# A change to a kernel

A Trainium2 kernel in Tile for eight cores. Each change is traced through the code before it is run; then its result is given, and at the end why.

## The inputs

From the reference program:

~~~python
D_MODEL = 2048
BATCH = 1
SEQ = 512
DEPTH = 2
D_FOURIER = D_MODEL // 4
FOURIER_GROUP = 128
N_FOURIER_GROUPS = D_FOURIER // FOURIER_GROUP
D_DIFF = D_MODEL // 2
DIFF_HEAD_DIM = 128
DIFF_HALF_DIM = DIFF_HEAD_DIM // 2
N_DIFF_HEADS = D_DIFF // DIFF_HEAD_DIM
D_GMLP = D_MODEL - D_FOURIER - D_DIFF
GMLP_GROUP = 128
N_GMLP_GROUPS = D_GMLP // GMLP_GROUP
CHUNK = 128
SPLIT_SIZES = (D_FOURIER, D_FOURIER, D_DIFF, D_DIFF, D_DIFF, D_DIFF, D_GMLP, D_GMLP, D_GMLP)
D_IN = sum(SPLIT_SIZES)
N_BUCKETS = 32
MAX_DISTANCE = 128
Q_BLOCK = 128
EPS = 1e-6
kernel_name = "hybrid_fourier_diffattn_sgu_encoder"
_drawn_inputs = setup_float32
def setup_float32(seed: int = 0) -> dict:
    key = jax.random.key(0)
    ks = jax.random.split(key, 13)
    nrm = jax.random.normal
    x = nrm(ks[0], (BATCH, SEQ, D_MODEL), jnp.float32)
    w_in = nrm(ks[1], (DEPTH, D_MODEL, D_IN), jnp.float32) * D_MODEL ** -0.5
    pre_gain = 1.0 + 0.02 * nrm(ks[2], (DEPTH, D_MODEL), jnp.float32)
    post_gain = 1.0 + 0.02 * nrm(ks[3], (DEPTH, D_MODEL), jnp.float32)
    w_fourier = nrm(ks[4], (DEPTH, D_FOURIER, D_FOURIER), jnp.float32) * D_FOURIER ** -0.5
    lambda_qk = 0.1 * nrm(ks[5], (DEPTH, 4, DIFF_HALF_DIM), jnp.float32)
    diff_out_gain = 1.0 + 0.02 * nrm(ks[6], (DEPTH, D_DIFF), jnp.float32)
    sg_v_gain = 1.0 + 0.02 * nrm(ks[7], (DEPTH, D_GMLP), jnp.float32)
    w_spatial = nrm(ks[8], (DEPTH, N_GMLP_GROUPS, CHUNK, CHUNK), jnp.float32) * CHUNK ** -0.5
    b_spatial = 1.0 + 0.02 * nrm(ks[9], (DEPTH, N_GMLP_GROUPS, CHUNK), jnp.float32)
    w_out = nrm(ks[10], (DEPTH, D_MODEL, D_MODEL), jnp.float32) * D_MODEL ** -0.5
    rel_bias = 0.5 * nrm(ks[11], (N_BUCKETS, N_DIFF_HEADS), jnp.float32)
    return {"x": x, "w_in": w_in, "pre_gain": pre_gain, "post_gain": post_gain,
            "w_fourier": w_fourier, "lambda_qk": lambda_qk, "diff_out_gain": diff_out_gain,
            "sg_v_gain": sg_v_gain, "w_spatial": w_spatial, "b_spatial": b_spatial,
            "w_out": w_out, "rel_bias": rel_bias}
def setup_float32(seed=0):
    import zlib
    import numpy as np
    out = dict(_drawn_inputs(seed))
    spreads = {}
    factors = {}
    for name, (base, spread) in spreads.items():
        noise = np.random.default_rng([zlib.crc32(name.encode()), seed]).standard_normal(out[name].shape)
        drawn = base * np.exp(spread * noise) if base else spread * noise
        out[name] = __import__('jax').numpy.asarray(drawn.astype(out[name].dtype))
    for name, factor in factors.items():
        out[name] = (out[name] * factor).astype(out[name].dtype)
    return out
def setup_inputs():
    return {k: jnp.asarray(v).astype(jnp.bfloat16) for k, v in setup_float32(0).items()}
~~~

## The kernel

This version passes the check below. Parts that the changes do not touch are left out, as marked.

~~~python
import math
import numpy as np
# ... lines 3 to 8 stand in the diff
ALU = mybir.AluOpType
# ... lines 10 to 38 stand in the diff
    bf = ml_dtypes.bfloat16
    n = np.arange(128)
    ang = 2 * np.pi * ((n[:, None] * n[None, :]) % 128) / 128
    cg, sg = np.cos(ang), np.sin(ang)
    cs = [np.concatenate([cg[:, h * 64:h * 64 + 64], -sg[:, h * 64:h * 64 + 64]], 1) for h in range(2)]
    rel = np.arange(1024) - 511
    a = np.abs(rel)
    large = 8 + np.array([int(np.floor(8 * math.log2(max(v, 1) / 8) / 4 + 1e-9)) if v >= 8 else 0 for v in a])
    bucket = np.where(rel > 0, 16, 0) + np.where(a < 8, a, np.minimum(large, 15))
    onehot = np.zeros((128, 1024))
    onehot[bucket[:1023], np.arange(1023)] = 1.0
    kc = np.concatenate([np.eye(128), cs[0], cs[1]], 1).astype(bf)
    oh = onehot[:32].astype(bf)
    selb = np.zeros((24, 3, 128), np.float32)
    for n, w in enumerate((1.0, 2.0, 1.0)):
        selb[n::3, n] = w
    s = np.arange(512)
    sang = 2 * np.pi * ((s[:, None] * s[None, :]) % 512) / 512
    dft = np.concatenate([np.cos(sang[:128]), np.sin(sang[:128])], 1).astype(bf)
    own = np.kron(np.eye(4), np.ones((2, 2))).astype(np.float32)
    return kc, oh, dft, selb.reshape(24, 384).astype(bf), own.reshape(64)
def kernel(tc, ins, outs):
    nc = tc.nc
    kc_np, oh_np, dft_np, selb_np, own_np = _consts()
    kc_d = nc.inline_tensor(kc_np, name="kconst")
    oh_d = nc.inline_tensor(oh_np, name="ohconst")
    selb_d = nc.inline_tensor(selb_np, name="selbconst")
    own_d = nc.inline_tensor(own_np, name="ownconst")
    dft_d = nc.inline_tensor(dft_np, name="dftconst")
    pid = nc.sync.partition_id()
    gpid = nc.gpsimd.partition_id()
    x = ins["x"]
    w_in, w_out = ins["w_in"], ins["w_out"]
    with (
        tc.sbuf_pool(name="const", bufs=1) as cp,
        tc.sbuf_pool(name="work", bufs=2) as wp,
        tc.psum_pool(name="ps", bufs=1) as pp,
        tc.tile_pool(name="dram", bufs=1, space=bass.MemoryType.DRAM) as dp,
    ):
        def ct(shape, dt, name, tag=None, bufs=1):
            return cp.tile(shape, dt, name=name, tag=tag or name, bufs=bufs)
        def pmm(shape=(128, 512), dt=F32, tag="mm"):
            return pp.tile(list(shape), dt, name="p" + tag, tag=tag, bufs={"mm": 3, "lg": 2, "z": 2, "o": 1}[tag])
        kc = ct([128, 384], BF, "kc")
        stg = ct([16, 128], BF, "stg")
        nc.scalar.dma_start(out=kc[:], in_=kc_d[:, :])
        nc.scalar.dma_start(out=stg[:], in_=ins["pre_gain"][0].rearrange("(k p) -> k p", p=128))
        nc.scalar.preload_act_table_set("natural_log_exp_and_others")
        ident = kc[:, 0:128]
        xt = ct([128, 4, 2048], BF, "xt", tag="big")
        xv = x[0].rearrange("(t p) d -> p t d", p=128)
        for t in range(4):
            nc.sync.dma_start(out=xt[:, t, :], in_=xv[:, t, :])
        pid = nc.sync.partition_id()
        W, Wo = [], []
        for l in range(2):
            share = {"vu1": "wq0", "g21": "wtk0", "bg1": "wk0"}
            W.append({n: ct([128, 16, 256 if n == "tk" else 128], BF, f"w{n}{l}", tag=share.get(f"{n}{l}"))
                      for n in ("k", "tk", "q", "vu", "g2", "bg")})
            Wo.append(ct([128, 2, 8, 256], BF, f"wo{l}"))
# ... lines 99 to 103 left out
        def pace(d, n):
            if len(paced) >= n:
                behind(d, paced[-n])
            while hold:
                behind(d, hold.pop())
            paced.append(d)
        def load_cols(dst, l, col, n):
            v = w_in[l].rearrange("(t p) c -> p t c", p=128)
            m = (n // 64) * (1 + l)
            for h in range(m):
                k = slice(h * 16 // m, (h + 1) * 16 // m)
                pace(nc.sync.dma_start(out=dst[:, k, :], in_=v[:, k, bass.ds(col, n)]), 3 + l)
        def load_w(l, names):
            w = W[l]
            for n in names:
                if n in ("q", "k", "bg"):
                    load_cols(w[n], l, pid * 128 + {"q": 1024, "k": 2048, "bg": 4096}[n], 128)
                elif n == "tk":
                    v = w_in[l].rearrange("(t p) c -> p t c", p=128)
                    for h in range(2):
                        k = slice(h * 8, h * 8 + 8)
                        pace(nc.sync.dma_start(out=w[n][:, k, 0:128], in_=v[:, k, bass.ds(pid * 128 + 3072, 128)]), 3 + l)
                        pace(nc.sync.dma_start(out=w[n][:, k, 128:192], in_=v[:, k, bass.ds(pid * 64, 64)]), 3 + l)
                        pace(nc.sync.dma_start(out=w[n][:, k, 192:256], in_=v[:, k, bass.ds(pid * 64 + 5632, 64)]), 3 + l)
                elif n == "vu":
                    load_cols(w[n][:, :, 0:64], l, pid * 64 + 5120, 64)
                else:
                    load_cols(w[n][:, :, 0:64], l, pid * 64 + 512, 64)
                    load_cols(w[n][:, :, 64:128], l, pid * 64 + 6144, 64)
        def load_wo(l):
            o = w_out[l]
            col = bass.ds(pid * 256, 256)
# ... lines 136 to 145 left out
        pace(nc.sync.dma_start(out=xown[:], in_=xv[:, :, bass.ds(pid * 256, 256)]), 3)
# ... lines 147 to 150 left out
        oh = ct([32, 1024], BF, "oh", tag="fin")
# ... lines 152 to 193 left out
        ss0 = ct([128, 4], F32, "ss0")
        def sumsq(t, e):
            sq = W[1]["k" if e is nc.scalar else "tk"][:].rearrange("p k c -> p (k c)")[:, 0:2048]
            if e is nc.scalar:
                e.activation(sq, xt[:, t, :], ACT.Square, accum_out=ss0[:, t:t + 1])
            else:
                e.scalar_tensor_tensor(sq, xt[:, t, :], 1.0, xt[:, t, :], op0=ALU.mult, op1=ALU.mult, accum_out=ss0[:, t:t + 1])
        def prep_x(s):
            xp = []
            for b in range(4):
                ps = pmm((128, 4, 256), BF, tag="z" if b < 2 else "lg")
                for u in range(2):
                    for d in range(4):
                        dd = b * 4 + d
                        nc.tensor.transpose(ps[:, d, u * 128:(u + 1) * 128], xt[:, 2 * s + u, dd * 128:(dd + 1) * 128], ident)
                xp.append(ps)
            for b in range(4):
                for d in range(4):
                    dd = b * 4 + d
                    if b % 2 == 0:
                        nc.vector.tensor_scalar(xT[s][:, dd, :], xp[b][:, d, :], pv[:, dd:dd + 1], None, op0=ALU.mult)
                    else:
                        nc.scalar.activation(xT[s][:, dd, :], xp[b][:, d, :], ACT.Copy, scale=pv[:, dd:dd + 1])
        relbb = ct([32, 128], BF, "relbb")
        xss = ct([128, 512], F32, "xss")
        def coll(stream, outs_):
            return tc.collective(replica_groups=GROUPS, shared_outs=outs_, sems=len(outs_), stream=stream)
        def bc(cc, i, dst, src, pat="R p f -> S p R f"):
            inc = cc.remote_dma_broadcast_einops(dst, src, remote_sem=cc.sems[i], repeat=pat)
            cc.wait_inc(cc.sems[i], inc, acquire=[dst])
        ov = outs[0][0].rearrange("(t p) (r f) -> p t r f", p=128, r=8)
        qT, kT, v, a, vs, vg, vu, gt, uvg, sown, yg, tk = ({} for _ in range(12))
        for l in range(2):
            qT[l] = ct([128, 512], BF, f"qT{l}", tag="qT")
            kT[l] = ct([128, 512], BF, f"kT{l}", tag="kT")
            tk[l] = ct([128, 4, 256], BF, f"tk{l}", tag="tk")
            v[l], a[l], vs[l] = tk[l][:, :, 0:128], tk[l][:, :, 128:192], tk[l][:, :, 192:256]
            vg[l] = ct([128, 4, 64], BF, f"vg{l}", tag="vg")
            vu[l] = ct([128, 512], BF, f"vu{l}", tag="vu")
            gt[l] = ct([128, 2, 2, 256], BF, f"gt{l}", tag="gt")
            sown[l] = ct([128, 4], F32, f"sown{l}", tag="sown")
            uvg[l] = ct([128, 8, 512], BF, f"uvg{l}", tag="big")
            yg[l] = [[ct([128, 8, 256], BF, f"yg{l}{s}{h}", tag=f"yg{s}{h}") for h in range(2)] for s in range(2)]
        def feat(n, l, s, mid=None):
            ps = pmm((128, 256))
            for k in range(16):
                if mid and k in mid:
                    mid[k]()
                nc.tensor.matmul(ps[:], W[l][n][:, k, :], hT(l, k, s), start=(k == 0), stop=(k == 15))
            return ps
        def sl(s):
            return slice(s * 256, (s + 1) * 256)
        def p_k(l, s, mid=None):
            ps = feat("k", l, s, mid)
            nc.vector.tensor_tensor(kT[l][:, sl(s)], ps[:], rbc[l][:, sl(s)], op=ALU.mult)
        def p_q(l, s, mid=None):
            ps = feat("q", l, s, mid)
            nc.vector.scalar_tensor_tensor(qT[l][:, sl(s)], ps[:], 0.125, rbc[l][:, sl(s)], op0=ALU.mult, op1=ALU.mult)
        def p_tok(l, s):
            for t in (2 * s, 2 * s + 1):
                ps = pmm((128, 256))
                o = (t % 2) * 128
                for k in range(16):
                    nc.tensor.matmul(ps[:], hT(l, k, s)[:, o:o + 128], W[l]["tk"][:, k, :], start=(k == 0), stop=(k == 15))
                rt = rtok[l][:, t:t + 1]
                nc.vector.tensor_scalar(tk[l][:, t, :], ps[:], rt, None, op0=ALU.mult)
        def order(*e):
            r = tc.manual_schedule(engines={getattr(mybir.EngineType, n) for n in e})
            r.__enter__()
# ... lines 263 to 273 stand in the diff
        NM = 0.1315
        def feat_ops(n, l, s, deps):
            key = f"{n}{l}{s}"
            for h in range(2):
                def fn(h=h):
                    if h == 0:
                        psn(key)
                    for k in range(8 * h, 8 * h + 8):
                        nc.tensor.matmul(X[key][:], W[l][n][:, k, :], hT(l, k, s), start=(k == 0), stop=(k == 15))
                op(f"{key}.{h}", "PE", 8 * NM, deps + ([f"ld{n}"] if l and n != "k" else [] if l else [f"ld0{n}"]) if h == 0 else [f"{key}.0"], fn, alloc=[("mm", key)] if h == 0 else [])
            return key
        def q_ops(l, s):
            key = feat_ops("q", l, s, [f"hg{s}", f"ssp{s}"] if l else [])
            op(f"qev{l}{s}", "DVE", .34, [key + ".1"] + [f"rbc{s}" if l else f"rb0{s}"], lambda: nc.vector.scalar_tensor_tensor(
                qT[l][:, sl(s)], X[key][:], 0.125, rbc[l][:, sl(s)], op0=ALU.mult, op1=ALU.mult), free=[key])
        def k_ops(l, s):
            key = feat_ops("k", l, s, [f"hg{s}", f"ssp{s}"] if l else [])
            op(f"kev{l}{s}", "DVE", .34, [key + ".1", f"rbc{s}" if l else f"rb0{s}"], lambda: nc.vector.tensor_tensor(
                kT[l][:, sl(s)], X[key][:], rbc[l][:, sl(s)], op=ALU.mult), free=[key])
        def tok_ops(l, s):
            for t in (2 * s, 2 * s + 1):
                key = f"tok{l}{t}"
                for h in range(2):
                    def fn(h=h, key=key, o=(t % 2) * 128):
                        if h == 0:
                            psn(key)
                        for k in range(8 * h, 8 * h + 8):
                            nc.tensor.matmul(X[key][:], hT(l, k, s)[:, o:o + 128], W[l]["tk"][:, k, :], start=(k == 0), stop=(k == 15))
                    op(f"{key}.{h}", "PE", 8 * NM, ([f"hg{s}", f"rtp{s}", "ldtk"] if l else ["ld0tka"]) if h == 0 else [f"{key}.0"] + ([] if l else ["ld0tk"]), fn, alloc=[("mm", key)] if h == 0 else [])
                op(f"tkev{l}{t}", "DVE", .4, [key + ".1", f"rtok{s}" if l else f"rt0{s}"], lambda t=t, key=key: nc.vector.tensor_scalar(
                    tk[l][:, t, :], X[key][:], rtok[l][:, t:t + 1], None, op0=ALU.mult), free=[key])
        def vu_ops(l, s):
            L = f"{l}{s}"
            key = f"vu{L}"
            deps = [f"hg{s}", f"ssp{s}"] if l else []
            for h in range(2):
                def fn(h=h):
                    if h == 0:
                        psn(key, shape=(128, 128))
                    for k in range(8 * h, 8 * h + 8):
                        for u in range(2):
                            nc.tensor.matmul(X[key][64 * u:64 * u + 64, :], W[l]["vu"][:, k, 0:64], hT(l, k, s)[:, u * 128:(u + 1) * 128],
                                             start=(k == 0), stop=(k == 15))
                op(f"{key}.{h}", "PE", .55, deps + ["ldvu" if l else "ld0vu"] if h == 0 else [f"{key}.0"], fn, alloc=[("mm", key)] if h == 0 else [])
            def ev():
                for u in range(2):
                    ts = slice((2 * s + u) * 128, (2 * s + u + 1) * 128)
                    nc.vector.tensor_tensor(vu[l][64:128, ts], X[key][64 * u:64 * u + 64, :], rbc[l][64 * u:64 * u + 64, ts], op=ALU.mult)
            op("vuev" + L, "DVE", .42, [key + ".1", f"rbc{s}" if l else f"rb0{s}"], ev, free=[key])
            def vg_():
                for t in (2 * s, 2 * s + 1):
                    nc.vector.scalar_tensor_tensor(vg[l][:, t, :], vs[l][:, t, :], srs[l][:, t:t + 1], vgain[:, l, :], op0=ALU.mult, op1=ALU.mult)
            op("vg" + L, "DVE", .4, [f"vrs{l}", "ld0ws"], vg_)
        def vnorm_ops(l, s):
            def jv_():
                for t in (2 * s, 2 * s + 1):
                    jv = wp.tile([128, 64], BF, name="jv")
                    nc.vector.scalar_tensor_tensor(jv[:], vs[l][:, t, :], 1.0, vs[l][:, t, :], op0=ALU.mult, op1=ALU.mult, accum_out=sown[l][:, t:t + 1])
            op(f"jv{l}{s}", "DVE", .28, [f"tkev{l}{t}" for t in (2 * s, 2 * s + 1)], jv_)
        def vnorm2_ops(l):
# ... lines 334 to 337 left out
            op(f"vadd{l}", "DVE", .35, [f"sv{l}", "ld0ws"], vadd)
# ... lines 339 to 342 left out
        def gate_ops(l, s, h):
# ... lines 344 to 346 left out
            key = feat_ops(n, l, s, [f"hg{s}", f"ssp{s}"] if l else [])
            def ev():
                nc.vector.tensor_tensor(g, X[key][:], rbc[l][:, sl(s)], op=ALU.mult)
                X["xc" + L] = wp.tile([128, 256], F32, name="xc", tag="f5", bufs=3)
                nc.vector.tensor_scalar(X["xc" + L][:], g, -40.0, None, op0=ALU.max)
            op("gev" + L, "DVE", .67, [key + ".1"] + [f"rbc{s}" if l else f"rb0{s}"], ev, free=[key], alloc=[("xc", "xc" + L)])
# ... lines 353 to 358 left out
            op("gex" + L, "ACT", 1.2, ["gev" + L], ex, alloc=[("sg", "sg" + L)], free=["xc" + L])
# ... lines 360 to 363 left out
            op("gg" + L, "DVE", .53 if h == 0 else .2, ["gex" + L] + ([f"vuev{l}{s}"] if h == 0 else []), g2_, free=["sg" + L])
        def attn_ops(l, i):
# ... lines 366 to 374 left out
            op("qk" + L, "PE", .37, [f"qev{l}{s}"] + kd, qk_, alloc=[("lg", f"lg{L}0"), ("lg", f"lg{L}1")])
            for c in range(2):
                def ttr(c=c):
# ... lines 378 to 380 left out
                    nc.vector.tensor_tensor_reduce(nl[:, c, :], X[f"lg{L}{c}"][:], tb[:, 384 - 128 * i:896 - 128 * i], -1.0, 3e38, ALU.add, ALU.min, nm[:, c:c + 1])
                op(f"ttr{L}{c}", "DVE", .61, ["qk" + L, "tbl"] + ([f"ttr{L}0"] if c else []), ttr, free=[f"lg{L}{c}"], alloc=[] if c else [("nl", "nl" + L)])
# ... lines 383 to 387 left out
                op(f"ex{L}{c}", "ACT", .71, [f"ttr{L}{c}"] + ([f"ex{L}0"] if c else []), ex, alloc=[] if c else [("p", "p" + L)], free=["nl" + L] if c else [])
# ... lines 389 to 394 left out
            op("dg" + L, "DVE", .6, [f"ex{L}1", "lam"], dg_, alloc=[("dg", "dg" + L)])
# ... lines 396 to 401 left out
            op("wt" + L, "PE", .53, ["dg" + L], wt_, alloc=[("lg", "wt" + L)], free=["p" + L, "dg" + L])
# ... lines 403 to 405 left out
            op("wts" + L, "ACT", .48, ["wt" + L], wts_, alloc=[("wts", "wts" + L)], free=["wt" + L])
# ... lines 407 to 411 left out
            op("pv" + L, "PE", .27, ["wts" + L] + [f"tkev{l}{t}" for t in range(4)] + ([f"pv{l}{i - 1}"] if u else []), pv_,
               alloc=[] if u else [("o", f"o{l}{s}")], free=["wts" + L])
        def y_ops(l, s):
# ... lines 415 to 423 left out
            op("yacp" + L, "PE", 1.45, ["vg" + L, f"gev{L}0", f"u{l}", f"small{l}"], yac_, alloc=[("mm", "yac" + L)])
# ... lines 425 to 427 left out
            op("yacv" + L, "DVE", .34, ["yacp" + L, f"gg{L}0"], yacv, free=["yac" + L])
# ... lines 429 to 432 left out
            op("sqb" + L, "ACT", .27, pvs, sqb_, free=["o" + L])
            def so_():
                nc.tensor.matmul(psn("bso" + L)[:], ones_bf[:], X["sqb" + L][:], start=True, stop=True)
            op("bso" + L, "PE", .14, ["sqb" + L], so_, alloc=[("mm", "bso" + L)])
# ... lines 437 to 439 left out
            op("og" + L, "DVE", .4, pvs + [f"gg{L}1", "lam"], og_, free=["o" + L])
# ... lines 441 to 443 left out
            op("ro" + L, "ACT", .82, ["bso" + L], ro_, free=["bso" + L])
# ... lines 445 to 447 left out
            op("ybv" + L, "DVE", .34, ["og" + L, "ro" + L], yb_)
        def out_ops(l, s):
            L = f"{l}{s}"
            tag = "lg" if (l, s) == (1, 1) else "z"
            for h in range(2):
                for j in range(2):
                    def fn(h=h, j=j):
# ... lines 455 to 461 left out
                    op(f"out{L}{h}{j}", "PE", 8 * NM, [("yac", "yb")[h] + L] + ["ldwo" if l else "ld0wo"] + ([f"out{L}0{j}"] if h else []), fn,
                       alloc=[] if h else [(tag, f"z{L}{j}")])
        def chain_ops(s):
# ... lines 465 to 470 left out
            for j in range(2):
                op(f"zsq{s}{j}", "ACT", .27, [f"out{L}1{j}"], lambda j=j: nc.scalar.activation(alloc_()[:, 0, j, :], X[f"z{L}{j}"][:], ACT.Square))
                op(f"zx{s}{j}", "DVE", .34, [f"out{L}1{j}", "resid"], lambda j=j: nc.vector.tensor_tensor(alloc_()[:, 1, j, :], X[f"z{L}{j}"][:], x1s(j), op=ALU.mult))
# ... lines 474 to 477 left out
            op(f"stp{s}", "PE", .54, [f"zsq{s}0", f"zsq{s}1", f"zx{s}0", f"zx{s}1", "pv2"], b_, alloc=[("mm", f"stp{s}")])
# ... lines 479 to 483 left out
            op(f"s1{s}", "DVE", .8, [f"stp{s}"], s1_, free=[f"stp{s}"])
        def chain2_ops(s):
# ... lines 486 to 490 left out
            op(f"rzp{s}", "PE", .28, [f"st{s}"], c1, alloc=[("mm", f"rzp{s}")])
# ... lines 492 to 494 left out
            op(f"rz{s}", "ACT", .82, [f"rzp{s}"], rz_, free=[f"rzp{s}"])
            def xg_():
# ... lines 497 to 499 left out
                for j in range(2):
                    INS["xg", s] = nc.vector.tensor_tensor(xg[:, j, :], xg[:, j, :], xg0[:, j, sl(s)], op=ALU.add)
            op(f"xg{s}", "DVE", 1.2, [f"rz{s}", "resid"], xg_)
            def x1_():
                for j in range(2):
                    zt = wp.tile([128, 256], F32, name="zt")
                    nc.vector.scalar_tensor_tensor(zt[:], X[f"z{L}{j}"][:], pv[:, 18 + j:19 + j], X["rz", s][:], op0=ALU.mult, op1=ALU.mult)
                    nc.vector.tensor_tensor(x1[:, j, sl(s)], x1[:, j, sl(s)], zt[:], op=ALU.add)
            op(f"x1{s}", "DVE", 1.7, [f"rz{s}", f"zx{s}0", f"zx{s}1", f"xg{s}"], x1_, free=[f"z{L}0", f"z{L}1"])
            def e_():
                p = psn(f"ssp{s}", shape=(128, 2, 256))
                for n in range(2):
                    for h in range(2):
                        nc.tensor.matmul(p[:, n, :], selb[:, 1 + n, :], ST[s][:, h, :], start=(h == 0), stop=(h == 1))
            op(f"ssp{s}", "PE", .56, [f"st{s}", f"rzp{s}"], e_, alloc=[("mm", f"ssp{s}")])
            r1 = rbc[1][:, sl(s)]
            def rb_():
                p, rz = X[f"ssp{s}"], X["rz", s]
                nc.vector.tensor_tensor(r1, p[:, 1, :], rz[:], op=ALU.mult)
                nc.vector.tensor_tensor(r1, r1, p[:, 0, :], op=ALU.add)
                nc.vector.tensor_tensor(r1, r1, rz[:], op=ALU.mult)
                nc.vector.tensor_tensor(r1, r1, xss[:, sl(s)], op=ALU.add)
                nc.vector.tensor_scalar(r1, r1, 0.0, None, op0=ALU.max)
            op(f"rb{s}", "DVE", 2.1, [f"ssp{s}", f"rz{s}"], rb_, free=[f"ssp{s}"])
            op(f"rbc{s}", "ACT", .85, [f"rb{s}"], lambda: rsq(r1, r1, 1.0 / 2048))
            def rt_():
                p = psn(f"rtp{s}", shape=(128, 2))
                for u in range(2):
                    t = 2 * s + u
                    nc.tensor.matmul(p[:, u:u + 1], rbc[1][0:1, t * 128:(t + 1) * 128], ones_f[0:1, 0:1], start=True, stop=True)
            op(f"rtp{s}", "PE", .4, [f"rbc{s}"], rt_, alloc=[("mm", f"rtp{s}")])
            op(f"rtok{s}", "DVE", .07, [f"rtp{s}"], lambda: nc.vector.tensor_copy(rtok[1][:, 2 * s:2 * s + 2], X[f"rtp{s}"][:]), free=[f"rtp{s}"])
            for j in range(2):
                def tr(j=j):
                    p = psn(f"xt{s}{j}")
                    for u in range(2):
                        t = 2 * s + u
                        nc.tensor.transpose(p[:, u * 128:(u + 1) * 128], x1[:, j, t * 128:(t + 1) * 128], identf[:])
                op(f"xt{s}{j}", "PE", .27, [f"x1{s}"], tr, alloc=[("mm", f"xt{s}{j}")])
                op(f"x1t{s}{j}", "DVE", .34, [f"xt{s}{j}", "x1tfree"], lambda j=j: nc.vector.tensor_copy(
                    x1t[:, 2 * s:2 * s + 2, j * 128:(j + 1) * 128], X[f"xt{s}{j}"][:].rearrange("p (t f) -> p t f", t=2)), free=[f"xt{s}{j}"])
        SZ = [wp.tile([128, 2], F32, name=f"sz{s}", bufs=1) for s in range(2)]
        RZT = [wp.tile([128, 2], F32, name=f"rzt{s}", bufs=1) for s in range(2)]
        fin = [ct([128, 2, 256], BF, f"fin{s}") for s in range(2)]
        def fsq_ops(s):
            for u in range(2):
                def fsq(u=u):
                    junk = wp.tile([128, 256], BF, name="jz")
                    nc.scalar.activation(junk[:], X[f"z1{s}{u}"][:], ACT.Square, accum_out=SZ[s][:, u:u + 1])
                op(f"fsq{s}{u}", "ACT", .36, [f"out1{s}1{u}"], fsq)
        def fin_ops(s, us, dep):
            n = us.stop - us.start
            r = RZT[s][:, us]
            key = f"{s}{us.start}"
            def parts():
                return szg0[:].rearrange("p r t -> p t r") if s == 0 else szg1[:, us.start:us.stop]
            op("frs" + key, "DVE", .09, [dep], lambda: nc.vector.reduce_sum(r, parts(), axis=AX.X))
            op("frz" + key, "ACT", .43, ["frs" + key], lambda: rsq(r, r, 1.0 / 2048))
            for u in range(us.start, us.stop):
                def ff(u=u):
                    zt = wp.tile([128, 256], F32, name="ztt")
# ... lines 561 to 567 stand in the diff
                CC["cc"] = CC["cm"].__enter__()
            return op("open" + name, "Pool", .1, after, fn, lat=0.0)
        def closed(name, after):
            return op("close" + name, "Pool", .05, after, lambda: CC["cm"].__exit__(None, None, None), lat=0.0)
        def send(name, dep, opening, i, dst, src, dma, pat="R p f -> S p R f", wait=0.7):
            return op(name, "Pool", .05, [dep, opening], lambda: bc(CC["cc"], i, dst(), src(), pat), dma=dma, lat=wait)
        uv = {}
        def uv_ops(l, last):
            def d_():
                p = psn(f"uv{l}", shape=(128, 512))
                for h in range(2):
                    for t in range(4):
                        nc.tensor.matmul(p[64 * h:64 * h + 64, :], a[l][:, t, :], dft[:, h, t, :], start=(t == 0), stop=(t == 3))
            op(f"dft{l}", "PE", 1.2, [f"tkev{l}{t}" for t in range(4)] + ([] if l else ["dftx1", "dftx2", "dftx3"]), d_, alloc=[("mm", f"uv{l}")])
            def c_():
                uv[l] = ct([128, 512], BF, f"uv{l}", tag="uv")
                INS['uvc', l] = nc.vector.tensor_copy(uv[l][:], X[f"uv{l}"][:])
            op(f"uvc{l}", "DVE", .6, [f"dft{l}"], c_, free=[f"uv{l}"])
            for s in range(2):
                vnorm_ops(l, s)
            o = opened(f"u{l}", lambda: [uvg[l][:], svg[l][:]], "u", last)
            op(f"jv{l}", "Pool", .02, [f"jv{l}0", f"jv{l}1"], lambda: None, lat=0.0)
            send(f"sv{l}", f"jv{l}", o, 1, lambda: svg[l][:], lambda: sown[l][:], .02)
            send(f"u{l}", f"uvc{l}", o, 0, lambda: uvg[l][:], lambda: uv[l][:], 2.91)
            vnorm2_ops(l)
            return [closed(f"u{l}", [f"u{l}", f"sv{l}"])]
        def ycoll_ops(l, s, last):
            o = opened(f"y{l}{s}", lambda: [yg[l][s][h][:] for h in range(2)], s, last)
            send(f"yac{l}{s}", f"yacv{l}{s}", o, 0, lambda: yg[l][s][0][:], lambda: X[f"yact{l}{s}"][:], 1.46)
            send(f"yb{l}{s}", f"ybv{l}{s}", o, 1, lambda: yg[l][s][1][:], lambda: X[f"ybt{l}{s}"][:], 1.46)
            return [closed(f"y{l}{s}", [f"yac{l}{s}", f"yb{l}{s}"])]
        def ccoll_ops(s, last):
            stv = lambda: ST[s][:].rearrange("p h f -> p (h f)")
            hgv = lambda: hg[s][:].rearrange("p r j f -> p r (j f)")
            def outs_():
                ST[s] = wp.tile([24, 2, 256], BF, name="st")
                return [stv(), hgv()]
            o = opened(f"c{s}", outs_, s, last)
            send(f"st{s}", f"s1{s}", o, 0, stv, lambda: X["s1", s][:].rearrange("p h f -> p (h f)"), .07, pat="R p f -> S (R p) f", wait=.8)
            chain2_ops(s)
            send(f"hg{s}", f"xg{s}", o, 1, hgv, lambda: X["xg", s][:].rearrange("p j f -> p (j f)"), 2.91)
            return [closed(f"c{s}", [f"st{s}", f"hg{s}"])]
        ST, INS = {}, {}
        prep = []
        SQE = nc.vector
        ARRIVE = dict(k=11.9, tka=15.8, tk=19.3, q=23.2, xown=33.5, dft=24.5, vu=25.4, g2=28.3, bg=31.2, ws=20.3, lqk=20.2)
        done = order("PE", "DVE", "Activation", "Pool")
        sumsq(0, nc.scalar)
        prep_x(0)
        nc.vector.tensor_copy(relbb[:], relb[:].to_broadcast([32, 128]))
        sumsq(1, SQE)
        drow = ct([128, 1024], BF, "drow", tag="rz")
        dscr = dp.tile([128, 1024], BF, name="dscr")
        tb = ct([128, 896], BF, "tb")
        rel = [pmm() for h in range(2)]
        for h in range(2):
            nc.tensor.matmul(rel[h][:], relbb[:], oh[:, h * 512:(h + 1) * 512], start=True, stop=True)
# ... lines 625 to 628 left out
        def dftx(t):
            for r in range(4):
                for h in range(2):
                    m = (t * r + (0, 3)[h]) % 4
                    src, sign = ((0, 1.0), (1, -1.0), (0, -1.0), (1, 1.0))[m]
                    nc.vector.tensor_scalar(dft[:, h, t, r:512:4], dft[:, src, 0, r:512:4], sign, None, op0=ALU.mult)
        for n, t in ARRIVE.items():
            op("ld0" + n, "in " + n, t, [], lambda: None, lat=0.0)
        for t in range(1, 4):
            op(f"dftx{t}", "DVE", 1.04, ["ld0dft"], lambda t=t: dftx(t))
# ... lines 639 to 643 left out
        def sml():
            small_loads(1)
            gq.dma_start(out=pg1[:], in_=ins["post_gain"][1, bass.ds(gpid * 256, 256)].partition_broadcast(128))
        op("tbl", "Pool", 6.0, [], tb_, lat=2.0)
        def norm_ops(s):
            ts = slice(2 * s, 2 * s + 2)
            if s:
                op("sq2", "ACT", 1.9, [], lambda: sumsq(2, nc.scalar))
                op("sq3", "DVE", 2.2, [], lambda: sumsq(3, SQE))
            op(f"ss{s}", f"in ss{s}", 0.0 if s else 10.8, ["sq2", "sq3"] if s else [], lambda: None, lat=0.0)
            op(f"rt0{s}", "ACT", .43, [f"ss{s}"], lambda: rsq(rtok[0][:, ts], ss0[:, ts], 1.0 / 2048))
            dg2 = []
            def dgx_():
                for u in range(2):
                    dg2.append(wp.tile([128, 128], F32, name="dgx", tag="dgx", bufs=4))
                    nc.vector.tensor_scalar(dg2[u][:], identf[:], ss0[:, 2 * s + u:2 * s + u + 1], None, op0=ALU.mult)
            op(f"dgx{s}", "DVE", .4, [f"ss{s}"], dgx_)
# ... lines 661 to 664 left out
            op(f"rp{s}", "PE", .52, [f"dgx{s}"], rp_, alloc=[("o", f"rp{s}")])
            op(f"rb0{s}", "ACT", .82, [f"rp{s}"], lambda: rsq(rbc[0][:, sl(s)], X[f"rp{s}"][:], 1.0 / 2048), free=[f"rp{s}"])
            op(f"xss{s}", "DVE", .33, [f"rp{s}"], lambda: nc.vector.tensor_copy(xss[:, sl(s)], X[f"rp{s}"][:]), free=[f"rp{s}"])
        sel = ct([128, 2, 2, 3], BF, "sel")
        op("pv2p", "PE", .12, [], lambda: nc.tensor.transpose(psn("pv2", shape=(128, 6), dt=BF)[:], stg2[:], ident[0:6, 0:6]), alloc=[("mm", "pv2")])
        def pv2_():
            nc.vector.tensor_copy(pv[:, 16:22], X["pv2"][:])
# ... lines 672 to 677 left out
        op("pv2", "DVE", .5, ["pv2p"], pv2_, free=["pv2"])
        wsT, pq = {}, {}
        def small_ops(l):
            def a_():
                nc.tensor.transpose(psn(f"sma{l}", shape=(128, 128), dt=BF)[:], ws[:, l, :], ident)
            op(f"sma{l}", "PE", .12, ["sml" if l else "ld0ws"], a_, alloc=[("mm", f"sma{l}")])
            def at():
                wsT[l] = ct([128, 128], BF, f"wsT{l}")
                nc.vector.tensor_copy(wsT[l][:], X[f"sma{l}"][:])
            op(f"wsT{l}", "DVE", .13, [f"sma{l}"], at, free=[f"sma{l}"])
# ... lines 688 to 691 left out
            op(f"smb{l}", "PE", .28, ["sml" if l else "ld0ws"], b_, alloc=[("mm", f"smb{l}")])
# ... lines 693 to 695 left out
            op(f"small{l}", "ACT", .48, [f"smb{l}", f"wsT{l}"], bt, free=[f"smb{l}"])
        x1 = ct([128, 2, 512], F32, "x1")
        xg0 = ct([128, 2, 512], BF, "xg0")
        x1t = ct([128, 4, 256], F32, "x1t", tag="x1t")
        def resid_ops():
            for j in range(2):
# ... lines 702 to 705 left out
                op(f"xo{j}", "PE", .3, ["ld0xown"], tr, alloc=[("mm", f"xo{j}")])
                op(f"x1c{j}", "DVE", .6, [f"xo{j}"], lambda j=j: nc.vector.tensor_copy(x1[:, j, :], X[f"xo{j}"][:]))
                op(f"xgc{j}", "DVE", .4, [f"x1c{j}", "pv2"], lambda j=j: nc.vector.tensor_scalar(xg0[:, j, :], X[f"xo{j}"][:], pv[:, 16 + j:17 + j], None, op0=ALU.mult), free=[f"xo{j}"])
            op("resid", "DVE", 0.0, ["xgc0", "xgc1", "lam"], lambda: None, lat=0.0)
            op("x1tfree", "DVE", 0.0, ["resid"], lambda: None, lat=0.0)
        lprod = ct([128, 2, 2, 64], F32, "lprod")
        lsum = ct([128, 2, 2], F32, "lsum")
        lexp = ct([128, 2, 2], F32, "lexp")
# ... lines 714 to 716 left out
        def lam_ops():
            def a_():
                nc.vector.tensor_tensor(lprod[:], lqk[:, :, 0:4:2, :], lqk[:, :, 1:4:2, :], op=ALU.mult)
                nc.vector.reduce_sum(lsum[:], lprod[:], axis=AX.X)
            op("lsum", "DVE", .8, ["ld0lqk"], a_)
            op("lexp", "ACT", .1, ["lsum"], lambda: nc.scalar.activation(lexp[:], lsum[:], ACT.Exp))
            def b_():
                nc.vector.tensor_tensor(neglam[:], lexp[:, :, 1], lexp[:, :, 0], op=ALU.subtract)
                for l in range(2):
                    li = 0.8 - 0.6 * math.exp(-0.3 * l)
                    nc.vector.tensor_scalar(neglam[:, l:l + 1], neglam[:, l:l + 1], -li, None, op0=ALU.add)
                    nc.vector.tensor_scalar(gl[:, l:l + 1], pv[:, 20 + l:21 + l], 1.0 - li, None, op0=ALU.mult)
                nc.vector.tensor_tensor(pgg[:], pv[:, 16:18], pv[:, 18:20], op=ALU.mult)
            op("lam", "DVE", .6, ["lexp", "pv2"], b_)
# ... lines 731 to 738 left out
        def ldwo0():
            hold.append(INS['uvc', 0])
            load_wo(0)
        def loads(deps, hold_, l_):
            for i, n in enumerate(l_):
                def fn(i=i, n=n):
                    if i == 0:
                        hold.append(INS[hold_])
                    load_wo(1) if n == "wo" else load_w(1, [n])
                    if i == len(l_) - 1:
                        while hold:
                            hold.pop()
                op("ld" + n, "SP", 0.0, deps if i == 0 else [f"ld{l_[i - 1]}"], fn, dma={"tk": 4.6, "wo": 4.6, "vu": 1.6}.get(n, 3.1), lat=1.0)
        last = uv_ops(0, [])
        op('ld0wo', 'SP', 0.0, ['uvc0'], ldwo0, dma=3.2, lat=0.0)
        op('ld1k', 'SP', 0.0, ['sq2', 'sq3', 'ld0wo'], lambda: load_w(1, ['k']), lat=0.0)
        last = [op('sml', 'Pool', 3.6, last, sml, lat=3.0)]
        for s in range(2):
            q_ops(0, s)
            vu_ops(0, s)
            gate_ops(0, s, 0)
            gate_ops(0, s, 1)
            attn_ops(0, 2 * s)
            attn_ops(0, 2 * s + 1)
            y_ops(0, s)
        small_ops(1)
        last = ycoll_ops(0, 0, last)
        loads(["ybv00"], ("yb", 0, 0), ["tk", "q"])
        out_ops(0, 0)
        chain_ops(0)
        last = ccoll_ops(0, last)
        loads(["s10"], ("s1", 0), ["vu"])
        loads(["xg0"], ("xg", 0), ["g2"])
        last = ycoll_ops(0, 1, last)
        loads(["ybv01"], ("yb", 0, 1), ["bg", "wo"])
        out_ops(0, 1)
        chain_ops(1)
        last = ccoll_ops(1, last)
        for s in range(2):
            k_ops(1, s)
            tok_ops(1, s)
        last = uv_ops(1, last)
        for s in range(2):
            q_ops(1, s)
            vu_ops(1, s)
            gate_ops(1, s, 0)
            gate_ops(1, s, 1)
            attn_ops(1, 2 * s)
            attn_ops(1, 2 * s + 1)
            y_ops(1, s)
        last = ycoll_ops(1, 0, last)
        szg0 = wp.tile([128, 8, 2], F32, name="szg0", bufs=1)
        szg1 = wp.tile([128, 2, 8], F32, name="szg1", bufs=1)
        FG = []
        y1 = yg[1][1]
        def tail_outs():
            FG.extend(ct([128, 8, 512] if s == 0 else [128, 2, 8, 256], BF, f"fing{s}", tag=f"xT{s}") for s in range(2))
            return [y1[0][:], y1[1][:], szg0[:], szg1[:, 0], szg1[:, 1], FG[0][:], FG[1][:, 0], FG[1][:, 1]]
        gates = [f"{n}1{s}.1" for n in ("k", "q", "vu", "g2", "bg") for s in range(2)] + [f"tok1{t}.1" for t in range(4)]
        o = opened("t", tail_outs, "t", last + gates)
        send("yac11", "yacv11", o, 0, lambda: y1[0][:], lambda: X["yact11"][:], 1.46)
        send("yb11", "ybv11", o, 1, lambda: y1[1][:], lambda: X["ybt11"][:], 1.46)
        out_ops(1, 0)
        fsq_ops(0)
        op("szs0", "Pool", .02, ["fsq00", "fsq01"], lambda: None, lat=0.0)
# ... lines 804 to 824 stand in the diff
~~~

## The check

Each version is built for the chip and then run in the instruction-level simulator with its race detector on. The run must end, and the outputs must be finite and agree with the reference within bounds. A version can fail by a data race, a semaphore race, a deadlock, NaN or inf, wrong values, a read of memory that it has not written, or a refusal by the build. The simulator fills memory that was never written with NaN and refuses most reads of bytes that still belong to an earlier tile. Tile gives a tile its slot at its first write; tiles of one tag take their slots in the order in which the code first writes them, while other ready work may be reordered; a deadlock over slots is found when the kernel is built. The race detector takes semaphore waits and drains, with what follows from them, as order. Queue order serves between TensorE's matmuls and transposes, except in the row-tile case below; on another engine it does not order a compute instruction's write after an earlier compute instruction's read, whatever the distance. It also counts as data races, when nothing orders them, two engines on one PSUM bank and 32-partition quadrant, reads included; two matmuls from different row tiles of one tiling mode into one bank and quadrant; and two Pool instructions in which different Q7 cores both read or both write the same 16 partitions, the cores being counted from each operand's start partition. A wait on an engine's compute instruction covers its earlier compute instructions. Most reads of SBUF or PSUM bytes last written under another tensor's name are refused, padding included.

## Change 1, to the kernel above

~~~diff
--- before.py
+++ after.py
@@ -3,6 +3,8 @@
 import ml_dtypes
 import concourse.bass as bass
 from concourse import mybir
+from concourse.libnrt import PhysicalAddress, get_dma_mask_from_physical
+from concourse.replica_groups import logical_to_physical_core_id
 BF = mybir.dt.bfloat16
 F32 = mybir.dt.float32
 ACT = mybir.ActivationFunctionType
@@ -10,29 +12,6 @@
 AX = mybir.AxisListType
 GROUPS = [list(range(8))]
 EPS = 1e-6
-ORDER = """
-ld0ws ld0lqk ld0k ld0bg ld0vu ld0q ld0xown ld0tka ld0tk ss0 ld0g2 ld0dft tbl k01.0 dgx0 k00.0 sq3 k00.1 sq2 openu0
-rp0 tok02.0 xss0 rb00 ss1 dgx1 k01.1 rt01 kev00 rt00 rp1 rb01 xss1 tok02.1 kev01 lsum tok01.0 tkev02 lexp tok03.0
-tok03.1 tok00.0 tkev03 jv01 tok00.1 dftx2 tok01.1 dftx3 tkev00 tkev01 dftx1 q00.0 jv00 dft0 jv0 sv0 pv2p q00.1 uvc0
-pv2 u0 ld0wo qev00 lam qk00 g200.0 vadd0 ttr000 vrs0 bg00.0 ex000 ttr001 vg01 ex001 qk01 vg00 smb0 ttr010 g200.1
-closeu0 sml dg00 ex010 bg00.1 ttr011 gev000 ex011 wt00 gev001 ld1k vu00.0 gex000 dg01 sma0 vu00.1 wsT0 wts00 wt01
-vuev00 small0 pv00 gg000 gex001 yacp00 wts01 gg001 yacv00 sma1 openy00 pv01 wsT1 q01.0 yac00 sqb00 og00 bso00 q01.1
-ro00 xo0 ybv00 out0001 qev01 yb00 ldtk x1c0 qk02 xgc0 out0000 ttr020 ttr021 ex020 xo1 out0010 closey00 openc0 x1c1
-ex021 xgc1 out0011 zsq00 dg02 resid zx00 wt02 zsq01 zx01 x1tfree stp0 wts02 qk03 s10 g201.0 ttr030 st0 ldvu ldq
-g201.1 ex030 ttr031 rzp0 ex031 gev010 vu01.0 rz0 vu01.1 dg03 yacp01 vuev01 gex010 xg0 wt03 gg010 pv02 hg0 ldg2
-wts03 bg01.0 x10 pv03 bg01.1 sqb01 yacv01 bso01 ssp0 gev011 ro01 rb0 smb1 gex011 q10.0 closec0 openy01 yac01 small1
-q10.1 gg011 rbc0 og01 vu10.0 ybv01 rtp0 qev10 yb01 ldbg rtok0 g210.0 out0100 out0101 closey01 openc1 out0111
-out0110 zx11 zsq11 vu10.1 zsq10 zx10 g210.1 ldwo vuev10 stp1 gev100 bg10.0 s11 gex100 bg10.1 st1 gg100 tok10.0
-gev101 tok10.1 gex101 rzp1 tkev10 k10.0 gg101 rz1 k10.1 xg1 xt01 ssp1 kev10 hg1 x1t01 tok11.0 rb1 xt00 tok11.1
-x1t00 rbc1 x11 k11.0 closec1 openu1 tkev11 k11.1 jv10 rtp1 kev11 tok13.0 rtok1 tok13.1 qk11 tkev13 tok12.0 ttr110
-ttr111 ex110 tok12.1 ex111 qk10 tkev12 bg11.0 ttr100 dg11 ex100 dft1 jv11 ttr101 jv1 sv1 q11.0 uvc1 ex101 vadd1 u1
-q11.1 dg10 vrs1 vg11 wt10 vg10 wt11 wts10 qev11 bg11.1 wts11 qk12 gev111 pv10 pv11 closeu1 ttr120 openy10 yacp10
-sqb10 gex111 og10 ttr121 bso10 ex120 vu11.0 gg111 yacv10 vu11.1 ro10 yac10 qk13 vuev11 ex121 g211.0 ybv10 ttr130
-yb10 g211.1 dg12 ex130 ttr131 out1000 gev110 ex131 out1001 gex110 closey10 opent dg13 out1010 gg110 wt13 fsq00
-yacp11 wts13 wt12 yacv11 out1011 wts12 yac11 pv12 fsq01 pv13 xt10 og11 sqb11 szs0 szg0 xt11 x1t10 bso11 x1t11 ro11
-out1100 frs00 frz00 ybv11 out1101 ff01 yb11 ff00 ffs0 fg0 out1111 out1110 fsq11 szg11 fsq10 szg10 frs11 outA1 frz11
-outA0 frs10 ff11 frz10 ff10 fg11 fg10 outB1 outB0 closet
-""".split()
 def input_shard_spec():
     return {}
 def _consts():
@@ -263,11 +242,73 @@
             return lambda: r.__exit__(None, None, None)
         ops, SLOTS = {}, {"mm": 3, "lg": 2, "z": 2, "o": 1, "nl": 2, "p": 2, "dg": 2, "wts": 2, "xc": 3, "sg": 3, "sq": 1}
         X = {}
-        def op(name, eng, dur, deps, fn, alloc=(), free=(), lat=None, dma=0.0, boost=0.0):
+        def op(name, eng, dur, deps, fn, alloc=(), free=(), lat=None, dma=0.0):
             assert name not in ops, name
             ops[name] = dict(name=name, eng=eng, dur=dur, deps=list(deps), fn=fn, alloc=list(alloc), free=list(free),
-                             lat=0.2 if lat is None else lat, dma=dma, boost=boost)
+                             lat=0.2 if lat is None else lat, dma=dma)
             return name
+        def schedule():
+            prio = {}
+            users = {n: [] for n in ops}
+            for n, o in ops.items():
+                for d in o["deps"]:
+                    users[d].append(n)
+            def pr(n):
+                if n not in prio:
+                    o = ops[n]
+                    prio[n] = o["dur"] + o["lat"] + o["dma"] + max((pr(u) for u in users[n]), default=0.0)
+                return prio[n]
+            for n in ops:
+                pr(n)
+            fin, start, efree, dma_free = {}, {}, {"PE": 12.0, "DVE": 12.9, "ACT": 14.2, "Pool": 9.0}, 31.2
+            live = {t: [] for t in SLOTS}
+            freed = {}
+            left = dict(ops)
+            out = []
+            while left:
+                best = {}
+                for n, o in left.items():
+                    if any(d not in fin for d in o["deps"]):
+                        continue
+                    t = efree.get(o["eng"], 0.0)
+                    for d in o["deps"]:
+                        t = max(t, fin[d] + (ops[d]["lat"] if ops[d]["eng"] != "PE" or o["eng"] != "PE" else 0.0))
+                    ok, want = True, {}
+                    for tag, key in o["alloc"]:
+                        want.setdefault(tag, []).append(key)
+                    for tag, keys in want.items():
+                        for x in range(len(keys)):
+                            at = len(live[tag]) + x - SLOTS[tag]
+                            if at >= 0:
+                                old = live[tag][at] if at < len(live[tag]) else None
+                                if old not in freed or freed[old][1] > 0:
+                                    ok = False
+                                else:
+                                    t = max(t, freed[old][0] + 0.2)
+                    if ok:
+                        best.setdefault(o["eng"], []).append((t, n))
+                assert best, list(left)
+                pick = []
+                for e, c in best.items():
+                    m = min(c)[0]
+                    pick.append(min(((t, -prio[n], n) for t, n in c if t <= m + SLACK.get(e, 0.0)), key=lambda v: (v[1], v[0])))
+                t, _, n = min(pick)
+                o = left.pop(n)
+                start[n] = t
+                e = t + o["dur"]
+                efree[o["eng"]] = e
+                if o["dma"]:
+                    e = max(e + 0.4, dma_free) + o["dma"]
+                    dma_free = e
+                fin[n] = e
+                for tag, key in o["alloc"]:
+                    live[tag].append(key)
+                    freed[key] = [0.0, sum(key in p["free"] for p in ops.values())]
+                for key in o["free"]:
+                    freed[key] = [max(freed[key][0], e), freed[key][1] - 1]
+                out.append(n)
+            return out
+        SLACK = {"PE": 0.25, "DVE": 0.1, "ACT": 0.1}
         def psn(key, tag="mm", shape=(128, 256), dt=F32):
             X[key] = pmm(shape, dt, tag)
             return X[key]
@@ -561,7 +602,17 @@
                     nc.vector.scalar_tensor_tensor(zt[:], X[f"z1{s}{u}"][:], RZT[s][:, u:u + 1], pg1[:], op0=ALU.mult, op1=ALU.mult)
                     nc.vector.tensor_tensor(fin[s][:, u, :], x1t[:, 2 * s + u, :], zt[:], op=ALU.add)
                 op(f"ff{s}{u}", "DVE", .87, ["frz" + key, f"x1t{s}0", f"x1t{s}1"], ff, free=[f"z1{s}{u}"])
-        CC, BOOST = {}, 0.0
+        def gather(cc, i, dst, src):
+            for arm in tc.SwitchCoreId([mybir.EngineType.Pool]):
+                first = arm.logical - arm.logical % 8
+                ranks = [logical_to_physical_core_id(first + r, arm.node_id_4) for r in range(8)]
+                root = PhysicalAddress.from_phys(ranks[0], node_id=arm.node_id_4)
+                masks = [get_dma_mask_from_physical(p, ranks[0]) for p in ranks]
+                r = arm.logical % 8
+                cc.remote_dma(dst(r), src, remote_sem=cc.sems[i], pid=root.pnc, routing_id=root.rid, dma_engine_mask=masks[r])
+                if r == 0:
+                    cc.wait_inc(cc.sems[i], sum(bin(m).count("1") for m in masks), acquire=[dst(q) for q in range(8)])
+        CC = {}
         def opened(name, outs_, stream, after):
             def fn():
                 CC["cm"] = coll(stream, outs_() if callable(outs_) else outs_)
@@ -804,21 +855,23 @@
         send("szg0", "szs0", o, 2, lambda: szg0[:], lambda: SZ[0][:], .02, wait=.5)
         fin_ops(0, slice(0, 2), "szg0")
         op("ffs0", "Pool", .02, ["ff00", "ff01"], lambda: None, lat=0.0)
-        send("fg0", "ffs0", o, 5, lambda: FG[0][:], lambda: fin[0][:].rearrange("p u f -> p (u f)"), 2.91)
-        for u in range(2):
-            op(f"outA{u}", "SP", .4, ["fg0"], dma=1.55, fn= lambda u=u: nc.sync.dma_start(out=ov[:, u], in_=FG[0][:, :, u * 256:(u + 1) * 256]))
+        op("fg0", "Pool", .1, ["ffs0", o], lambda: gather(CC["cc"], 5, lambda r: FG[0][:, r, :], fin[0][:].rearrange("p u f -> p (u f)")), dma=.4, lat=1.0)
+        def outA():
+            with tc.If(pid == 0):
+                for u in range(2):
+                    nc.sync.dma_start(out=ov[:, u], in_=FG[0][:, :, u * 256:(u + 1) * 256])
+        op("outA", "SP", .8, ["fg0"], outA, dma=3.1)
         out_ops(1, 1)
         fsq_ops(1)
         for u in range(2):
             send(f"szg1{u}", f"fsq1{u}", o, 3 + u, lambda u=u: szg1[:, u], lambda u=u: SZ[1][:, u:u + 1], .02, pat="R p f -> S p (R f)", wait=.5)
             fin_ops(1, slice(u, u + 1), f"szg1{u}")
-            send(f"fg1{u}", f"ff1{u}", o, 6 + u, lambda u=u: FG[1][:, u], lambda u=u: fin[1][:, u], 1.46)
-            op(f"outB{u}", "SP", .4, [f"fg1{u}"], dma=1.6, fn=lambda u=u: nc.sync.dma_start(out=ov[:, 2 + u], in_=FG[1][:, u]))
+            op(f"fg1{u}", "Pool", .1, [f"ff1{u}", o], lambda u=u: gather(CC["cc"], 6 + u, lambda r: FG[1][:, u, r, :], fin[1][:, u]), dma=.2, lat=1.0)
+            def outB(u=u):
+                with tc.If(pid == 0):
+                    nc.sync.dma_start(out=ov[:, 2 + u], in_=FG[1][:, u])
+            op(f"outB{u}", "SP", .4, [f"fg1{u}"], outB, dma=1.6)
         closed("t", ["szg0", "fg0", "szg10", "szg11", "fg10", "fg11", "yac11", "yb11"])
-        issued = set()
-        for n in ORDER:
-            assert issued.issuperset(ops[n]["deps"]), n
+        for n in schedule():
             ops[n]["fn"]()
-            issued.add(n)
-        assert len(issued) == len(ops)
         done()
~~~

### Trace

1. Hunks in the diff's order.
- Imports: `PhysicalAddress`, `get_dma_mask_from_physical`, `logical_to_physical_core_id`.
- `ORDER` is removed. `op` loses `boost`, and `schedule()` with `SLACK` now computes the issue order from `ops`, `SLOTS`, `alloc` and `free`.
- `gather` is new: one `remote_dma` per core to rank 0, on `cc.sems[i]`, with a wait in the `r == 0` arm. `BOOST` goes.
- `fg0`: the broadcast into `FG[0]` becomes `gather` on semaphore 5. `outA0` and `outA1` become one `outA` under `tc.If(pid == 0)`.
- `fg10`, `fg11`: gathers on semaphores 6 and 7 into `FG[1][:, u, r, :]`. `outB` is put under `tc.If(pid == 0)`.
- The final loop runs over `schedule()`, without the issued and length asserts.

2. Does `schedule()` still respect the dependencies that the removed assert checked? A candidate is skipped on `if any(d not in fin for d in o["deps"])`, and `fin[n]` is set only when the op is popped and appended to `out`. Every name therefore follows its deps. `while left:` ends only when every op has been emitted, so the dropped length assert is covered.

3. Can the order overrun a PSUM tag? `mm` has 3 slots. The first three allocations give `at` = -3, -2, -1 as `live` grows, so no wait is asked. The fourth has `at = 3 + 0 - 3 = 0` and looks at the oldest key; it is refused while `freed[old][1] > 0`. Thus the fourth tile is emitted only after every releasing op of the first.
- For `qk`, two `lg` keys are wanted together: with `live` at 2, `at` is 0 and 1, so both old keys must be free.
- For `o`, one slot: `sqb` and `og` both name `o` in `free`, so the count starts at 2 and both must be emitted.
- PSUM is `mm` 3 + `lg` 2 + `z` 2 + `o` 1 = 8 tiles, each at most one bank, unchanged.
The order is thus consistent with slot rotation for the tags in `SLOTS`.

4. Tags outside `SLOTS`: `jv`, `zt` and `ztt` are written and read by DVE within one op, and `jz` is an ACT junk tile. Each such lifetime ends in its own op. Others, such as `yact`, stand in left-out lines and cannot be checked.

5. Weight slots: `vu1` shares `wq0`, and `ldvu` depends on `s10`, not on `q01.1`. Could the load overwrite weights still to be read? Tile's release of the old tile depends on all its accessors, and the load waits for that release. The last `wq0` reader, `q01.1`, needs no layer-1 load, so no cycle is visible. `g21` on `wtk0` and `bg1` on `wk0` come after `xg0` and `ybv01`; both follow the layer-0 token and k projections through `uvc0` and attention.

6. `hold` and pacing under a new order: `loads` pushes `INS[hold_]` in its first op, whose dep is the producer's op, and `pace` empties `hold` at the next DMA. Load groups interleaving on SP still place the held edge on the group's own first DMA. The semaphores and tile dependencies remain Tile's.

7. Is a leftover `boost=` or `BOOST` use possible? No printed `op` call passes either; left-out lines are unseen.

8. Closure binding: `fg1{u}` uses `lambda u=u: gather(CC["cc"], 6 + u, lambda r: FG[1][:, u, r, :], fin[1][:, u])`. The inner lambda sees the bound `u`: trip 0 uses semaphore 6 and trip 1 semaphore 7. `outB(u=u)` is bound too, and `outA` runs its own loop.

9. Shapes: `FG[0]` is [128, 8, 512], so `dst(r)` is [128, 512], and `fin[0]` as `p (u f)` is 2·256 = 512. `FG[1]` is [128, 2, 8, 256], so `dst(r)` is [128, 256], and `fin[1][:, u]` is [128, 256]. Core r fills slot r: r = 0, 3 and 7 write disjoint column ranges, and all eight together cover every byte that `outA` and `outB` read. `ov` is `p t r f`, and `FG[0][:, :, u * 256:(u + 1) * 256]` is [128, 8, 256], matching `ov[:, u]`; `FG[1][:, u]` matches `ov[:, 2 + u]`.

10. Semaphore count: each sender uses `masks[r]`, computed for the path from its physical core to `ranks[0]`. Rank 0 waits for `sum(bin(m).count("1") for m in masks)`, one count for each engine bit of all eight senders. The Trainium skill's DMA page states that each participating engine's last write posts +1 after its data and that only the full count means all has landed. The wait is for the whole total on a semaphore that within this collective is used by this gather alone, so no partial value can satisfy it. That `remote_dma` posts exactly the popcount is not shown by the printed lines.

11. Do the other seven cores hang? They have no `wait_inc` in their arm, and no increments are sent to their semaphores 5 to 7. `szg0`, `szg10` and `szg11` remain broadcasts. The closing op needs only names emitted on the same Pool queue.

12. May a sender write into root's `FG` before root has finished with `xT`? `FG` tiles take tags `xT0` and `xT1`, and stay in `tail_outs` as `shared_outs` of the collective. `opent` depends on `gates`, which lists every second-half layer-1 projection, so readers of `hT` are emitted before the opening. The opening handshake is the same for `fg0` as for `szg0`.

13. Does root read `FG` after the wait? `acquire=[dst(q) for q in range(8)]` covers all slots, and `fg0` precedes `outA` by its dep, so Tile sees the acquire before the SP DMA. On other ranks the `If` body is skipped, so unwritten `FG` is never read there. Its condition uses the `pid` rebound by `nc.sync.partition_id()`, a value of the engine that issues the DMA. SP is outside `order("PE", "DVE", "Activation", "Pool")`.

14. Sources: `fg0` depends on `ffs0`, which needs `ff00` and `ff01`; `fg1u` depends on `ff1u`. `fin[0]` and `fin[1]` are single tiles, each half written once.

15. Non-root cores now write nothing to `outs[0]`. Formerly every core wrote all of it. Whether the comparison takes one core's copy or all eight is not shown. If all, the ranks 1 to 7 would present unwritten output, which reads as NaN. This is the main residual risk.

16. Weighing: the scheduler keeps deps and slots, and gather shapes, bindings and counts agree. The riskiest new access is the `FG` read under `tc.If(pid == 0)`, closed by `cc.wait_inc(..., acquire=[dst(q) for q in range(8)])`. The open point is the output on ranks other than 0, with the increment count per mask behind it. The forecast is a pass, with NaN in unwritten outputs the likeliest failure otherwise.

Verdict before the run: it passes the check (chance of passing: 64 in 100).

### Result

The version passed the check.

## Why change 1 passed

A near version read memory that it had not written, or went out of bounds:

~~~text
concourse.bass_interp.WorkerFailure: Worker process crashed during simulation: 2 (exit code 1), 3 (exit code 1), 4 (exit code 1), 5 (exit code 1), 6 (exit code 1), 7 (exit code 1), 8 (exit code 1)
Worker 2 raised RuntimeError: Attempt to read data for sbuf tensor fing0_1769 (id: 215) accessed memory that's potentially conflicting with
- hg0_201 (line 58, id: 47)
(The other workers' errors are in this exception's `raised`, and on stderr.)
~~~

From that version to this one:

~~~diff
--- before.py
+++ after.py
@@ -857,6 +857,9 @@
         op("ffs0", "Pool", .02, ["ff00", "ff01"], lambda: None, lat=0.0)
         op("fg0", "Pool", .1, ["ffs0", o], lambda: gather(CC["cc"], 5, lambda r: FG[0][:, r, :], fin[0][:].rearrange("p u f -> p (u f)")), dma=.4, lat=1.0)
-        for u in range(2):
-            op(f"outA{u}", "SP", .4, ["fg0"], dma=1.55, fn= lambda u=u: nc.sync.dma_start(out=ov[:, u], in_=FG[0][:, :, u * 256:(u + 1) * 256]))
+        def outA():
+            with tc.If(pid == 0):
+                for u in range(2):
+                    nc.sync.dma_start(out=ov[:, u], in_=FG[0][:, :, u * 256:(u + 1) * 256])
+        op("outA", "SP", .8, ["fg0"], outA, dma=3.1)
         out_ops(1, 1)
         fsq_ops(1)
@@ -865,5 +868,8 @@
             fin_ops(1, slice(u, u + 1), f"szg1{u}")
             op(f"fg1{u}", "Pool", .1, [f"ff1{u}", o], lambda u=u: gather(CC["cc"], 6 + u, lambda r: FG[1][:, u, r, :], fin[1][:, u]), dma=.2, lat=1.0)
-            op(f"outB{u}", "SP", .4, [f"fg1{u}"], dma=1.6, fn=lambda u=u: nc.sync.dma_start(out=ov[:, 2 + u], in_=FG[1][:, u]))
+            def outB(u=u):
+                with tc.If(pid == 0):
+                    nc.sync.dma_start(out=ov[:, 2 + u], in_=FG[1][:, u])
+            op(f"outB{u}", "SP", .4, [f"fg1{u}"], outB, dma=1.6)
         closed("t", ["szg0", "fg0", "szg10", "szg11", "fg10", "fg11", "yac11", "yb11"])
         for n in schedule():
~~~

The change is most exposed in who owns the gathered bytes. `gather` sends every core's slice to `ranks[0]` only, so `FG[0]` and `FG[1]` get contents on rank 0 and on no other core. Their slots carry tags `xT0` and `xT1`, which held earlier tiles. Any read of `FG` on another rank would therefore find another tile's bytes. `with tc.If(pid == 0):` around the `ov` stores keeps those reads off the other ranks.

The near version lacks that line at both places and issues the stores everywhere; its one other difference is that `outA` is two ops there, with their own time estimates. Its message says so: worker 2 reads `fing0_1769` and meets `hg0_201`. Workers 2 to 8 crash, seven of eight; the missing one is likely rank 0. `outB` over `FG[1]` has the same defect, but no message for it is printed.

On rank 0, eight senders fill slots r = 0 to 7. `cc.wait_inc(cc.sems[i], sum(...), acquire=[dst(q) for q in range(8)])` makes its later reads wait for all of them. It executes nothing itself. The join pads the other arms to the same count, so they do not hang.

The deciding rule, that most reads of bytes still belonging to an earlier tile are refused, comes from the check's terms and the message.

On a chip. No chip run of this version is shown, and a pass in the simulator leaves that open.

The trace in hindsight. Step 13 decided it: "On other ranks the `If` body is skipped, so unwritten `FG` is never read there" is exactly what the near version lacks. Step 16 then names the `acquire` line as the closure, which protects rank 0 only; the `If` protects the rest. Step 4 has one slip without effect: `jv` is only written, never read. Step 11 ends right, but that the other arms have no `wait_inc` is not enough: after the join every rank carries rank 0's count, and it is the padding that meets it.

The result settles step 15: outputs left unwritten on ranks other than 0 do not fail this check. It also supports step 10's popcount total, whose increment per mask was a guess from unprinted builder behaviour. Steps 4 and 7 left the omitted lines open, as they said. Step 12 speaks of `xT`; the message shows that `hg0` conflicts with `fing0`, and `gates` lists the layer-1 projections that depend on `hg`.

To carry over. When a broadcast is replaced by a gather to one rank, check every later read of the destination on the ranks that no longer receive it, and that it sits under a guard for the receiving rank.
